# A change to a kernel

A Trainium2 kernel in raw Bass. Each change is traced through the code before it is run; then its result is given, and at the end why.

## The inputs

From the reference program:

~~~python
D_MODEL = 2048
BATCH = 1
SEQ = 256
DEPTH = 1
D_MIX = D_MODEL
C_CONV = D_MIX // 2
HEAD_DIM = 64
N_HEADS = (D_MIX - C_CONV) // HEAD_DIM
N_KV = 2
GROUP = N_HEADS // N_KV
ATTN_W = N_HEADS * HEAD_DIM
KV_W = N_KV * HEAD_DIM
CONV_WIDTH = 31
WINDOW = 128
BLOCK = 128
LN_EPS = 1e-5
NEG_INF = -1e30
DEEPNORM_ALPHA = (2 * DEPTH) ** 0.25
DEEPNORM_BETA = (8 * DEPTH) ** -0.25
SPLIT_SIZES = (C_CONV, C_CONV, C_CONV, ATTN_W, KV_W, KV_W, ATTN_W)
D_IN = sum(SPLIT_SIZES)
SPLIT_POINTS = tuple(int(p) for p in np.cumsum(SPLIT_SIZES)[:-1])
MEM_LEN = 256
EPS = 1e-6
NEG = -1e30
BIG = 1e30
NSA_HEADS = 8
NSA_KV_HEADS = 2
NSA_GROUP = NSA_HEADS // NSA_KV_HEADS
NSA_DK = 128
NSA_DV = 128
CMP_LEN = 32
CMP_STRIDE = 16
CMP_HIDDEN = 256
SEL_BLOCK = 64
SEL_TOP = 16
WINDOW_2 = 512
NSA_QBLOCK = 64
GLA_HEADS = 4
GLA_DK = 128
GLA_DV = 256
GLA_GATE_RANK = 16
GLA_GATE_NORM = 16.0
GLA_CHUNK = 64
D_MIX_2 = NSA_HEADS * NSA_DV + GLA_HEADS * GLA_DV
MEM_HEADS = 4
MEM_DH = 128
def setup_inputs(seed=0):
    out = dict(first_inputs(seed))
    for name, value in second_inputs(seed + 1).items():
        if name != "x":
            out[name + "_2"] = value
    return out
def setup_inputs(seed=0):
    import zlib
    import numpy as np
    out = dict(_drawn_inputs(seed))
    spreads = {}
    factors = {'b_in': 7.48,
     'conv_b': 6.968,
     'conv_ln_g': 2.712,
     'conv_ln_b': 8.0,
     'sinks': 8.0,
     'g_q_2': 2.92,
     'g_kc_2': 7.798,
     'g_ks_2': 5.559,
     'g_kw_2': 5.297,
     'b_gk_2': 3.714,
     'g_gla_out_2': 3.132,
     'g_cross_2': 8.0,
     'g_mem_2': 8.0,
     'g_cq_2': 8.0,
     'g_ck_2': 8.0,
     'g_ffn_2': 8.0}
    for name, (base, spread) in spreads.items():
        noise = np.random.default_rng([zlib.crc32(name.encode()), seed]).standard_normal(out[name].shape)
        drawn = base * np.exp(spread * noise) if base else spread * noise
        out[name] = jnp.asarray(drawn.astype(out[name].dtype))
    for name, factor in factors.items():
        out[name] = (out[name] * factor).astype(out[name].dtype)
    return out
~~~

## The kernel

This version passes the check below. Parts that the changes do not touch are left out, as marked.

~~~python
from contextlib import ExitStack
import concourse.bass as bass
from concourse import mybir
P = 128
ALU = mybir.AluOpType
ACT = mybir.ActivationFunctionType
F32 = mybir.dt.float32
F32R = mybir.dt.float32r
I32 = mybir.dt.int32
U8 = mybir.dt.uint8
AX_X = mybir.AxisListType.X
T = 256
TT = T // P
D = 2048
KT = D // P
NG = 512
STEP = 2
CHUNK = 4
LEAD = 3
# ... lines 20 to 25 left out
KVH = 2
# ... lines 27 to 30 left out
QH = 8
DK = 128
NCMP = (T - 32) // 16 + 1
# ... lines 34 to 36 left out
MH = 4
# ... lines 38 to 43 left out
def stack_kernel(nc, a, out):
    w_in, w_out, w_in2, w_out2 = a["w_in"][0], a["w_out"][0], a["w_in_2"][0], a["w_out_2"][0]
    groups = []
    def group(name, w, col, n, kt=KT, k0=0):
        groups.append(dict(name=name, w=w, col=col, n=n, kt=kt, k0=k0))
    for name, col, n in (("cm0", 0, 512), ("cm1", T, 512),
# ... lines 50 to 52 left out
                         ("ga0", 2 * C, 512), ("ga1", 2 * C + 512, 512)):
# ... lines 54 to 59 stand in the diff
                         ("lr1", 4904, 512), ("lr2", 5416, 256)):
# ... lines 61 to 67 stand in the diff
        group(f"co{j}", a["w_co_2"][0], NG * j, NG, kt=4)
    PARTS = ((0, 6), (6, 5))
    for part, (g0, n) in enumerate(PARTS):
# ... lines 71 to 79 left out
    G = {g["name"]: g for g in groups}
# ... lines 81 to 85 left out
    for g in groups:
        for c in range(g["kt"] // CHUNK):
# ... lines 88 to 90 left out
            src = g["w"].rearrange("(k p) n -> p k n", p=P)[:, k:k + CHUNK, g["col"]:g["col"] + g["n"]]
# ... lines 92 to 106 left out
    with ExitStack() as ctx:
        def sem(name):
            return ctx.enter_context(nc.semaphore(name))
# ... lines 110 to 112 left out
        ctx.enter_context(nc.sbuf_tensor("fence", [P, (nc.sbuf_usable_end - BASE) // 4 - 16], F32))
        at0 = BASE / KIB
        def put(name, kib, shape, dt=F32):
            return place(name, at0 + kib, shape, dt)
# ... lines 117 to 120 left out
        aH = put("aH", 80, [P, KT, T], F32R)
        aL = put("aL", 96, [P, KT, T], F32R)
# ... lines 123 to 131 left out
        ident = const("ident", [P, P])
        ones = const("ones", [P, T])
        NCOL = 101
        cols = const("cols", [P, 197])
# ... lines 136 to 150 left out
        ps_g = [[ctx.enter_context(nc.psum_tensor(f"ps_g{p}{t}", [P, NG], F32)) for t in range(TT)]
                for p in range(2)]
        ps_m = [ctx.enter_context(nc.psum_tensor(f"ps_m{i}", [P, NG], F32)) for i in range(4)]
# ... lines 154 to 159 left out
        s_free = [sem(f"pair{p}_evacuated") for p in range(2)]
# ... lines 161 to 167 left out
        s_xl = sem("operand_lo")
# ... lines 169 to 186 left out
        def pair_of(g):
            return g["i"] % 2
        def evacuated(e, g, later=None):
            e.wait_ge(s_free[pair_of(g)], TT * (g["i"] // 2 + 1) + plus(later, TT))
        def psum_ready(e, g, later=None):
# ... lines 192 to 198 stand in the diff
            builds[f"gu{j}"] = (unit_at, 2)
# ... lines 200 to 203 left out
        def build_pe(pe, name, src, before=None, only=None, later=None):
            u0, n = builds[name]
            turn = UNITS_GU if name.startswith("gu") else 4
            for u in (range(n) if only is None else only):
                if u0 + u >= turn:
                    pe.wait_ge(s_xl, u0 + u - turn + 1 + plus(later, UNITS_GU))
                    if before is not None:
                        before(u)
                elif before is not None:
                    before(u)
                for k in range(2):
                    for t in range(TT):
                        last = pe.transpose(build_bank(name, u)[:, (2 * k + t) * P:(2 * k + t + 1) * P],
                                            src(2 * u + k, t), ident[:])
                last.then_inc(s_xt, 1)
        def build_act(act, name, dst, gain=None, before=None, only=None, later=None, offset=None):
            u0, n = builds[name]
            for u in (range(n) if only is None else only):
                act.wait_ge(s_xt, u0 + u + 1 + plus(later, UNITS_GU))
                if before is not None:
                    before(u)
                bank = build_bank(name, u)
                if gain is None:
                    act.copy(dst(2 * u, 2).rearrange("p k t -> p (k t)"), bank[:]).then_inc(s_xh, 1)
                else:
                    for k in range(2):
                        dst_k, src_k = dst(2 * u + k, 1).rearrange("p k t -> p (k t)"), bank[:, k * T:(k + 1) * T]
                        if offset is None:
                            last = act.activation(dst_k, src_k, ACT.Copy, scale=gain(2 * u + k))
                        else:
                            last = act.activation(dst_k, src_k, ACT.Identity, scale=gain(2 * u + k),
                                                  bias=offset(2 * u + k))
                    last.then_inc(s_xh, 1)
        def build_dve(dve, name, dst_hi, dst_lo, gain=None, only=None, later=None):
            u0, n = builds[name]
            for u in (range(n) if only is None else only):
                dve.wait_ge(s_xh, u0 + u + 1 + plus(later, UNITS_GU))
                bank = build_bank(name, u)
                if gain is None:
                    dve.tensor_tensor(dst_lo(2 * u, 2).rearrange("p k t -> p (k t)"), bank[:],
                                      dst_hi(2 * u, 2).rearrange("p k t -> p (k t)").bitcast(F32),
                                      ALU.subtract).then_inc(s_xl, 1)
                else:
                    for k in range(2):
                        last = dve.scalar_tensor_tensor(
                            out=dst_lo(2 * u + k, 1).rearrange("p k t -> p (k t)"), in0=bank[:, k * T:(k + 1) * T],
                            scalar=gain(2 * u + k), in1=dst_hi(2 * u + k, 1).rearrange("p k t -> p (k t)").bitcast(F32),
                            op0=ALU.mult, op1=ALU.subtract)
                    last.then_inc(s_xl, 1)
        def built(name, k_tiles_done):
            return builds[name][0] + k_tiles_done // 2
        def A(buf, k0=0):
            return lambda k, n: buf[:, k0 + k:k0 + k + n, :]
# ... lines 257 to 262 left out
        def gemm(pe, g, j, opH, opL, before=None, later=None):
            s = g["s0"] + j
            if j == 0 and g["i"] >= 2:
                pe.wait_ge(s_free[pair_of(g)], TT * (g["i"] // 2) + plus(later, TT))
            if before is not None:
                before(j)
            pe.wait_ge(s_hi, s + 1 + plus_steps(later))
            pe.wait_ge(s_lo, s + 1 + plus_steps(later))
            n = g["n"]
            for k in range(STEP):
                wh = step_view(hi, s)[:, k * n:(k + 1) * n]
                wl = step_view(lo, s)[:, k * n:(k + 1) * n]
                kk = STEP * j + k
                first, final = kk == 0, kk == g["kt"] - 1
                for t in range(TT):
                    dst = ps_g[pair_of(g)][t][:, :n]
                    xh = opH(kk, 1)[:, 0, t * P:(t + 1) * P]
                    xl = opL(kk, 1)[:, 0, t * P:(t + 1) * P]
                    pe.matmul(dst, xh, wh, start=first, stop=False)
                    pe.matmul(dst, xh, wl, start=False, stop=False)
                    last = pe.matmul(dst, xl, wh, start=False, stop=final)
            last.then_inc(s_used, 1)
        def gemm_T(pe, g, j, before=None):
# ... lines 286 to 304 left out
        def split_hi(act, s, later=None):
            if s >= n_steps:
                return
            if s == 0:
                act.wait_ge(s_first, 32)
            else:
                wait_raw(act, chunk_of_step[s], later)
            if s >= NSLOT:
                act.wait_ge(s_used, s - NSLOT + 1 + plus_steps(later))
            act.copy(step_view(hi, s), raw_view(s)).then_inc(s_hi, 1)
# ... lines 315 to 353 left out
        CB, CLG, CLB, GM, GC, GME, GF, BGK, GQ, GKC, GKS, GKW, GCQ, GCK = (
# ... lines 355 to 388 left out
        s_ycl = sem("y_conv_lo")
# ... lines 390 to 442 left out
        var_ln = stat[:, 0:2]
# ... lines 444 to 450 left out
        ss_parts = stat[:, 29:33].rearrange("p (a t) -> p a t", a=2)
# ... lines 452 to 461 stand in the diff
        cqT = put("cqT", 124, [P, MH, T])
        sS3 = put("sS3", 128, [P, MH, TT, T])
        pT3 = put("pT3", 136, [P, MH, TT, TT, P])
# ... lines 465 to 471 left out
        ss_m, ss_x2, ss_x3, colcq = st3[:, 0:2], st3[:, 2:4], st3[:, 4:6], st3[:, 6:7]
        ss_ck, ss_cq = st3[:, 8:16], st3[:, 16:24]
        mx3, den3 = st2[:, 0:8].rearrange("p (u t) -> p u t", t=2), st2[:, 8:16].rearrange("p (u t) -> p u t", t=2)
        s_ckr = sem("cross_keys_ready")
# ... lines 476 to 482 left out
        s_sqs = sem("squares_scratch")
# ... lines 484 to 491 left out
        s_t2c = sem("bank0_copied")
# ... lines 493 to 519 left out
        s_y2n = sem("nsa_rows_ready")
# ... lines 521 to 526 stand in the diff
        def _(sp):
            def load(c, src=None, later=None):
                ch = chunks[c]
                if c >= NRAW:
                    old = chunks[c - NRAW]
                    if old["step"] is None:
                        sp.wait_ge(s_direct, old["direct"] + 1)
                    else:
                        sp.wait_ge(s_lo, old["step"] + 2 + plus_steps(later))
                dst = raw[:, c % NRAW, :ch["k"] * ch["n"]].rearrange("p (k n) -> p k n", k=ch["k"])
                if "halves" in ch:
                    for ks, landed in (((0, STEP), s_first), ((STEP, CHUNK), s_raw[0])) if c == 0 else (
                            ((0, CHUNK), s_raw[c % NRAW]),):
                        for h in range(2):
                            sp.dma_start(dst[:, slice(*ks), h * T:(h + 1) * T], ch["halves"][h][:, slice(*ks), :]
                                         ).then_inc(landed, 16)
                else:
# ... lines 544 to 551 stand in the diff
                    sp.dma_start(w_gk2[:], a["w_gk2_2"][0]).then_inc(s_p2, 16)
                    for i, w in enumerate(("w_ck2_2", "w_cv2_2")):
                        sp.dma_start(w_c2[:, i], a[w][0].rearrange("(k p) n -> p k n", p=P)).then_inc(s_p2, 16)
# ... lines 555 to 558 left out
                if g is not None and g["name"] in bias_groups and c == g["c0"]:
# ... lines 560 to 562 left out
                    if i >= 5:
                        sp.wait_ge(bias_used, i - 4)
# ... lines 565 to 568 left out
                if g is not None and g["name"] in ("wo0", "wo1") and c == g["c0"]:
                    i = int(g["name"][2])
                    sp.wait_ge(s_pv, HEADS)
# ... lines 572 to 604 left out
        def _(pool):
# ... lines 606 to 652 left out
            pool.dma_start(sinks[:], a["sinks"][0].partition_broadcast(P)).then_inc(s_par, 16)
# ... lines 654 to 660 stand in the diff
        KT_AT = after_kv + 2
# ... lines 662 to 670 left out
        def _(pe):
            pe.wait_ge(s_pool, 2)
            def x_T(us):
                build_pe(pe, "x", lambda k, t: x[:, t, k * P:(k + 1) * P],
                         lambda u: pe.wait_ge(s_x[u // 2], 16), only=us)
            x_T([0, 1])
            def param_columns():
                pe.wait_ge(s_par, N_PAR)
                pe.wait_ge(s_xl, built("x", KT))
# ... lines 680 to 762 left out
            for g in groups[:11]:
                for j in range(g["ns"]):
# ... lines 765 to 776 left out
                    if p - 1 in GATE:
                        h = GATE.index(p - 1)
                        build_pe(pe, "yattn", lambda k, t: q_sb[:, t, k * P:(k + 1) * P], before_y,
                                 only=range(2 * h, 2 * h + 2))
# ... lines 781 to 788 left out
            def before_wo(g):
                def wait(j):
                    if g["name"] == "wo0":
                        if j < 4:
                            pe.wait_ge(s_xl, built("yattn", 2 * j + 2))
                        else:
                            pe.wait_ge(s_ycl, j - 3)
                return wait
            def y_operand(first, second):
                return lambda k, n: first[:, k:k + n, :] if k < 8 else second[:, k - 8:k - 8 + n, :]
# ... lines 799 to 808 stand in the diff
                    pe.wait_ge(s_t2c, t2[0])
                if isinstance(ready, str):
                    evacuated(pe, G[ready])
                elif ready is not None:
                    pe.wait_ge(s_t2s, ready)
            def unit_end(last):
                last.then_inc(s_t2, 1)
                t2[0] += 1
# ... lines 817 to 976 left out
            def before_y2(u):
# ... lines 978 to 980 left out
                    pe.wait_ge(s_goc, 4)
# ... lines 982 to 994 stand in the diff
                    if here in compress_after:
# ... lines 996 to 1008 left out
                    if here == ("nwin", 0):
                        pe.wait_ge(s_t2c, t2[0])
# ... lines 1011 to 1040 left out
                    if g["name"] == "lr2" and 1 <= j <= 4:
# ... lines 1042 to 1057 stand in the diff
                if u >= 2:
# ... lines 1059 to 1072 left out
            def pv3(u):
# ... lines 1074 to 1078 left out
                for t in range(TT):
                    for m in range(TT):
# ... lines 1081 to 1115 stand in the diff
                        scores3(j - 2)
# ... lines 1117 to 1125 left out
            for g in groups[35:39]:
                for j in range(g["ns"]):
                    if g["name"] == "co0" and j == 1:
                        oc_T(1)
                    gemm(pe, g, j, A(ocH), A(ocL),
                         (lambda j: pe.wait_ge(s_xl, built("oc", 2 * j + 2))) if g["name"] == "co0" else None)
# ... lines 1132 to 1135 left out
            def hidden_T(j, later=None):
                def before(u):
# ... lines 1138 to 1161 left out
        def _(act):
# ... lines 1163 to 1197 left out
            def probs_copy(u, h):
# ... lines 1199 to 1202 left out
                act.copy(pT[:, h, :], ps_m[2][:, 0:3 * P]).then_inc(s_pTc, 1)
# ... lines 1204 to 1209 left out
            def part_copy(i):
                act.wait_ge(s_lns, 2 * i + 1)
                act.copy(ln_part[:], ps_m[1][:, 0:T]).then_inc(s_lnp, 1)
            def conv_silu(q):
                act.wait_ge(s_lnx, q + 1)
                for c in (2 * q, 2 * q + 1):
                    last = act.activation(cT[:, c, :], cT[:, c, :], ACT.Silu, scale=cols[:, CLG + c:CLG + c + 1],
                                          bias=cols[:, CLB + c:CLB + c + 1])
                last.then_inc(s_lny, 1)
# ... lines 1219 to 1224 stand in the diff
                    here = (g["name"], j)
# ... lines 1226 to 1270 left out
                    if p == LN + 8:
                        conv_hi(1)
# ... lines 1273 to 1279 stand in the diff
                act.wait_ge(s_var, roots[0] + 1)
                act.activation(ap, ap, ACT.Sqrt).then_inc(s_sqrt, 1)
                roots[0] += 1
            t2 = [0]
            def bank0(*copies):
                act.wait_ge(s_t2, t2[0] + 1)
                for out_, in_, scale in copies:
# ... lines 1287 to 1295 stand in the diff
                act.wait_ge(s_xn, 4 + part)
                for t in range(TT):
                    if part or t:
                        act.wait_ge(s_act, 2 * part + t)
# ... lines 1300 to 1306 stand in the diff
                act.wait_ge(s_direct, 4 * (i + 1))
                act.copy(hid[:, i * T:(i + 1) * T], ps_m[3 - i][:, 0:T]).then_inc(s_hid, 1)
# ... lines 1309 to 1312 left out
            def exps2(u):
                act.wait_ge(s_sm2, u + 1)
                act.activation(sS2[:, u % 2, 0:P], sS2[:, u % 2, 0:P], ACT.Exp, bias=mx2[:, u, 0:1],
                               accum_out=den2[:, u, 0:1])
                act.activation(sS2[:, u % 2, P:], sS2[:, u % 2, P:], ACT.Exp, bias=mx2[:, u, 1:2],
                               accum_out=den2[:, u, 1:2]).then_inc(s_exp2, 1)
            def probs2_copy(u):
# ... lines 1320 to 1322 left out
                act.copy(pT2[:, u % 2, :], ps_m[3][:, 0:3 * P]).then_inc(s_pTc2, 1)
# ... lines 1324 to 1347 left out
            def nsa_squares(n):
                t, h = divmod(n, QH)
                if n == 0:
                    act.wait_ge(s_yn2, 2 * QH)
                    act.wait_ge(s_t2c, t2[0])
                if n == QH:
                    act.wait_ge(s_nsq, 1)
                last = act.activation(stg2[:, h // 4, (h % 4) * DK:(h % 4 + 1) * DK], yn[:, t, h, :], ACT.Square,
                                      accum_out=ss_n[:, n:n + 1])
                if h == QH - 1:
                    last.then_inc(s_nsq, 1)
            def gla_squares(i):
                t, hp = divmod(i, 2)
                act.wait_ge(s_goc, i + 1)
                for h in range(2):
                    last = act.activation(sc8[:, t, 2 * hp + h, :], yg[:, t, 2 * hp + h, :], ACT.Square,
                                          accum_out=ss_g[:, 4 * t + 2 * hp + h:4 * t + 2 * hp + h + 1])
                last.then_inc(s_gsq, 1)
# ... lines 1366 to 1377 stand in the diff
                        row_squares(1, 3 * NG, D)
                        root(ss)
                    if here == ("nq0", 3):
                        heads2(kcT, 0, None)
                        heads2(vcT, 0, None)
# ... lines 1383 to 1388 stand in the diff
                        hid_copy(0)
                    if here == ("nslc", 1):
                        root(ss_q[:, 1])
                        act.wait_ge(s_t2, t2[0] + 1)
                        act.activation(hidTk[:, :, 0:2 * NCMP],
                                       ps_m[0][:, 0:64].rearrange("p (a b) -> p a b", a=2)[:, :, 0:2 * NCMP],
                                       ACT.Silu).then_inc(s_t2c, 1)
# ... lines 1396 to 1409 left out
                    if here == ("nwin", 5):
                        act.wait_ge(s_c2v, HIDTV_CLEARED)
                        act.wait_ge(s_t2, t2[0] + 1)
                        for hk in range(2):
                            for kv in range(KVH):
                                src = ps_m[0][:, hk * 32 + kv * NCMP:hk * 32 + (kv + 1) * NCMP]
# ... lines 1416 to 1465 left out
            evacuated(act, G["lr1"])
            evacuated(act, G["lar0"])
# ... lines 1468 to 1491 stand in the diff
                    last = act.activation(sS3[:, u, t, :], ps_m[2 * (u % 2)][:, t * T:(t + 1) * T], ACT.Exp,
                                          scale=ss_cq[:, t * MH + u:t * MH + u + 1], bias=mx3[:, u, t:t + 1],
                                          accum_out=den3[:, u, t:t + 1])
                last.then_inc(s_exp3, 1)
# ... lines 1496 to 1518 stand in the diff
                        root(ss_cq)
# ... lines 1520 to 1572 left out
        def _(dve):
            def link(ins):
                n_dve[0] += 1
                ins.then_inc(s_dve, 1)
                dve.wait_ge(s_dve, n_dve[0])
            split_to = [0]
            def keep_up(p):
                for q in range(split_to[0], p + LEAD + 1):
                    split_lo(dve, q)
                    split_to[0] = q + 1
# ... lines 1583 to 1715 left out
            for p in range(8, LN + 11):
# ... lines 1717 to 1756 left out
                    conv_lo(2)
# ... lines 1758 to 1766 stand in the diff
                    last = dve.scalar_tensor_tensor(out=x[:, t, c], in0=x[:, t, c], scalar=ALPHA, in1=b,
# ... lines 1768 to 1773 stand in the diff
                    dve.tensor_tensor(x[:, t, c], x[:, t, c], ps_g[pair_of(g)][t][:], ALU.add
                                      ).then_inc(s_free[pair_of(g)], 1)
# ... lines 1776 to 1784 left out
            def rooted(ap):
                roots[0] += 1
                dve.wait_ge(s_sqrt, roots[0])
# ... lines 1788 to 1793 stand in the diff
                for t in range(TT):
                    last = dve.scalar_tensor_tensor(out=x[:, t, c0:c1], in0=x[:, t, c0:c1], scalar=mean_ln[:, t:t + 1],
                                                    in1=ln_rows[:, 0, c0:c1], op0=ALU.subtract, op1=ALU.mult)
                link(last)
                for t in range(TT):
                    last = dve.scalar_tensor_tensor(out=x[:, t, c0:c1], in0=x[:, t, c0:c1], scalar=var_ln[:, t:t + 1],
                                                    in1=ln_rows[:, 1, c0:c1], op0=ALU.mult, op1=ALU.add)
# ... lines 1801 to 1820 stand in the diff
            variance(ss, D)
            rooted(ss)
# ... lines 1823 to 1825 left out
            def evac_rows(name, dst, a0=0, a1=None):
                g = G[name]
                psum_ready(dve, g)
                for t in range(TT):
                    take(g, t, dst(t), a0, a1 or g["n"]).then_inc(s_free[pair_of(g)], 1)
# ... lines 1831 to 1834 left out
            def q_rows(i):
                evac_rows(f"nq{i}", lambda t: nq[:, t, 4 * i:4 * i + 4, :].rearrange("p h d -> p (h d)"))
                rows = nq[:, :, 4 * i:4 * i + 4, :]
                sums = ss_q[:, i].rearrange("p (t h) -> p t h", t=TT)
# ... lines 1839 to 1846 left out
            def kv_rows(i, name, v_):
                g = G[name]
                psum_ready(dve, g)
                for t in range(TT):
                    take(g, t, stg2[:, t, 0:T], 0, T)
                    take(g, t, v_[:, t, :], T, 2 * T).then_inc(s_free[pair_of(g)], 1)
                evacuated(dve, g)
                rows = stg2[:, :, 0:T].rearrange("p t (h d) -> p t h d", h=KVH)
                sums = ss_k[:, i].rearrange("p (t h) -> p t h", t=TT)
# ... lines 1856 to 1858 left out
                rooted(ss_k[:, i])
                dve.tensor_tensor(rows, rows, sums.unsqueeze(3).to_broadcast([P, TT, KVH, DK]),
# ... lines 1861 to 1866 stand in the diff
            dve.tensor_reduce(fold[:], ident[:].rearrange("p (a b) -> p b a", b=32), AX_X, ALU.add)
            dve.memset(pc[:], 0.0).then_inc(s_t2s, 1)
            keep_up(G["nq0"]["s0"] + 4)
            dve.wait_ge(s_t2c, 2)
# ... lines 1871 to 2091 left out
            def residual(name, later=None):
                g = G[name]
                j = int(name[-1])
                psum_ready(dve, g, later)
# ... lines 2096 to 2125 stand in the diff
                for t in range(TT):
# ... lines 2127 to 2139 stand in the diff
            head_squares(cqn[:], scr4[:], ss_cq.rearrange("p (t h) -> p t h", t=TT))
            variance(ss_cq, DK)
# ... lines 2142 to 2153 left out
            for t in range(TT):
                dve.tensor_scalar(cvn[:, t, :], ps_g[pair_of(g)][t][:], ss_m[:, t:t + 1], None,
                                  ALU.mult).then_inc(s_free[pair_of(g)], 1)
# ... lines 2157 to 2230 left out
~~~

## The check

Each version is built for the chip and then run in the instruction-level simulator with its race detector on. The run must end, and the outputs must be finite and agree with the reference within bounds. A version can fail by a data race, a semaphore race, a deadlock, NaN or inf, wrong values, a read of memory that it has not written, or a refusal by the build. The simulator fills memory that was never written with NaN and refuses most reads of bytes that still belong to an earlier tile. The race detector takes semaphore waits and drains, with what follows from them, as order. Queue order serves between TensorE's matmuls and transposes, except in the row-tile case below; on another engine it does not order a compute instruction's write after an earlier compute instruction's read, whatever the distance. It also counts as data races, when nothing orders them, two engines on one PSUM bank and 32-partition quadrant, reads included; two matmuls from different row tiles of one tiling mode into one bank and quadrant; and two Pool instructions in which different Q7 cores both read or both write the same 16 partitions, the cores being counted from each operand's start partition. A wait on an engine's compute instruction covers its earlier compute instructions. Most reads of SBUF or PSUM bytes last written under another tensor's name are refused, padding included.

## Change 1, to the kernel above

~~~diff
--- before.py
+++ after.py
@@ -54,6 +54,7 @@
         group(name, w_in, col, n)
     for j in range(4):
         group(f"wo{j}", w_out, NG * j, NG)
+    group("mk", a["w_ck_2"][0], 0, NG)
     for name, col, n in (("ncmp", 1024, 512), ("nq0", 0, 512), ("nq1", 512, 512), ("nslc", 1536, 512),
                          ("nwin", 2048, 512), ("glq0", 2560, 280), ("lq1", 2840, 256),
                          ("lar0", 4632, 272), ("lk", 3096, 512), ("lv0", 3608, 512), ("lv1", 4120, 512),
@@ -61,7 +62,6 @@
         group(name, w_in2, col, n)
     for j in range(4):
         group(f"w2o{j}", w_out2, NG * j, NG)
-    group("mk", a["w_ck_2"][0], 0, NG)
     group("mq", a["w_cq_2"][0], 0, NG)
     group("mv", a["w_cv_2"][0], 0, NG)
     for j in range(4):
@@ -192,7 +192,7 @@
             e.wait_ge(s_used, g["s0"] + g["ns"] + plus_steps(later))
         builds = {}
         unit_at = 0
-        for name, n in (("x", 8), ("yattn", 4), ("h", 8), ("y2", 16 // 2), ("mem", 8), ("hq", 8), ("oc", 2), ("hf", 8)):
+        for name, n in (("x", 8), ("yattn", 4), ("mem", 8), ("h", 8), ("y2", 16 // 2), ("hq", 8), ("oc", 2), ("hf", 8)):
             builds[name] = (unit_at, n)
             unit_at += n
         for j in range(FF // NG):
@@ -452,10 +452,14 @@
         memn = put("memn", 128, [P, TT, D])
         mH = put("mH", 144, [P, KT, T], F32R)
         mL = put("mL", 181.75, [P, KT, T], F32R)
-        sq_m = put("sq_m", 120, [P, D])
-        ckn = put("ckn", 197.75, [P, TT, MH, DK])
+        sq_mem = put("sq_mem", 80, [P, D])
+        keysH = put("keysH", 144, [P, KT, T], F32R)
+        keysL = [put("keysL0", 160, [P, 8, T], F32R), put("keysL1", 112, [P, 8, T], F32R)]
+        keys = put("keys", 132, [P, TT, MH * DK])
+        sq_m = put("sq_m", 128, [P, D])
+        ckn = put("ckn", 112, [P, TT, MH, DK])
         cvn = put("cvn", 201.75, [P, TT, MH * DK])
-        cqn = put("cqn", 112, [P, TT, MH, DK])
+        cqn = put("cqn", 197.75, [P, TT, MH, DK])
         scr4 = put("scr4", 116, [P, TT, MH, DK])
         ocn = put("ocn", 116, [P, TT, MH, DK])
         ckT = put("ckT", 120, [P, MH, T])
@@ -521,6 +525,14 @@
         s_y2g = sem("gla_rows_ready")
         s_rl = sem("gla_gate_ready")
         s_mem = sem("mem_landed")
+        s_kept = sem("memory_operand_stored")
+        s_kkept = sem("memory_keys_stored")
+        s_back = sem("memory_operand_and_keys_back")
+        kept_hi = nc.dram_tensor("kept_hi", (P, KT, T), F32R, kind="Internal").ap()
+        kept_lo = nc.dram_tensor("kept_lo", (P, KT, T), F32R, kind="Internal").ap()
+        kept_keys = nc.dram_tensor("kept_keys", (P, TT, MH * DK), F32, kind="Internal").ap()
+        def keys_lo(k, n):
+            return keysL[k // 8][:, k % 8:k % 8 + n, :]
         conv_units = 8 * TAPS
         n_dve = [0]
         @block.sync
@@ -544,8 +556,8 @@
                     sp.dma_start(dst, ch["src"] if src is None else src).then_inc(s_raw[c % NRAW], 16)
             for c, ch in enumerate(chunks[:G["fg0"]["c0"]]):
                 g = ch["group"]
-                if g is not None and g["name"] == "w2o2" and c == g["c0"]:
-                    sp.wait_ge(s_xl, built("y2", KT))
+                if g is not None and g["name"] == "wo2" and c == g["c0"]:
+                    sp.wait_ge(s_ycl, 4)
                     sp.dma_start(memn[:], a["mem_2"][0].rearrange("(t p) d -> p t d", p=P)).then_inc(s_mem, 16)
                 if g is not None and g["name"] == "nq1" and c == g["c0"]:
                     sp.wait_ge(bias_used, 4)
@@ -654,7 +666,20 @@
             pool.dma_start(bgate[:], a["b_nsa_gate_2"][0].partition_broadcast(P)).then_inc(s_par, 16)
             pool.memset(hT[:, :, 0:TAPS - 1], 0.0).then_inc(s_pad, 1)
             window_mask()
+            pool.wait_ge(s_xl, built("mem", KT))
+            pool.dma_start(kept_hi, keysH[:]).then_inc(s_kept, 16)
+            for h in range(2):
+                pool.dma_start(kept_lo[:, 8 * h:8 * h + 8, :], keysL[h][:]).then_inc(s_kept, 16)
             layer_two_constants()
+            evacuated(pool, G["mk"])
+            pool.dma_start(kept_keys, keys[:]).then_inc(s_kkept, 16)
+            pool.wait_ge(s_kept, 48)
+            pool.wait_ge(s_kkept, 16)
+            pool.wait_ge(s_xl, built("y2", KT))
+            pool.dma_start(ckn[:].rearrange("p t h d -> p t (h d)"), kept_keys).then_inc(s_back, 16)
+            pool.wait_ge(s_back, 16)
+            pool.dma_start(mH[:], kept_hi).then_inc(s_back, 16)
+            pool.dma_start(mL[:], kept_lo).then_inc(s_back, 16)
         WINDOW_CONSTS = 7
         POOL_CONSTS = 19
         after_kv = G["kv"]["s0"] + 8
@@ -799,10 +824,17 @@
             for g in groups[11:15]:
                 for j in range(g["ns"]):
                     gemm(pe, g, j, y_operand(yaH, aH[:, 8:]), y_operand(yaL, aL[:, 8:]), before_wo(g))
+                    u = g["s0"] + j - G["wo2"]["s0"] - 4
+                    if 0 <= u < 8:
+                        build_pe(pe, "mem", lambda k, t: memn[:, t, k * P:(k + 1) * P],
+                                 lambda u: pe.wait_ge(s_mem, 16), only=[u])
             def h_T(us):
                 build_pe(pe, "h", lambda k, t: x[:, t, k * P:(k + 1) * P],
                          lambda u: pe.wait_ge(s_xn, u + 1 if u < 2 else u // 2 + 2), only=us)
-            h_T([0, 1])
+            for j in range(G["mk"]["ns"]):
+                gemm(pe, G["mk"], j, A(keysH), keys_lo, lambda j: pe.wait_ge(s_xl, built("mem", 2 * j + 2)))
+                if j in (3, 6):
+                    h_T([j // 3 * 2 - 2, j // 3 * 2 - 1])
             t2 = [0]
             def unit_begin(ready=None):
                 if t2[0] >= 1:
@@ -982,13 +1014,13 @@
                 if u == 4:
                     pe.wait_ge(s_y2g, 1)
             lq1 = G["lq1"]["s0"]
-            for g in groups[15:28]:
+            for g in groups[16:29]:
                 for j in range(g["ns"]):
                     gemm(pe, g, j, A(aH), A(aL),
                          (lambda j: pe.wait_ge(s_xl, built("h", 2 * j + 2))) if g["name"] == "ncmp" else None)
                     here = (g["name"], j)
-                    if g["name"] == "ncmp" and j in (0, 2, 4):
-                        h_T([j + 2, j + 3])
+                    if g["name"] == "ncmp" and j in (1, 3):
+                        h_T([j + 3, j + 4])
                     if here == ("nq0", 2):
                         stg_heads(0, 1)
                         stg_heads(2, 1)
@@ -1042,16 +1074,31 @@
                         gla_out(j - 1)
                     if g["name"] == "lr2" and j in y2_units:
                         build_pe(pe, "y2", y2_src, before_y2, only=y2_units[j])
-            for g in groups[28:32]:
+            def hq_T(u):
+                evacuated(pe, G[f"w2o{u // 2}"])
+                build_pe(pe, "hq", lambda k, t: x[:, t, k * P:(k + 1) * P], only=[u])
+            def cross_T(buf, h, rows=None):
+                unit_begin()
+                if rows is None:
+                    pe.wait_ge(s_ckr, 1)
+                else:
+                    evacuated(pe, G[rows])
+                for i, (hh, t) in enumerate([(hh, t) for hh in (h, h + 1) for t in range(TT)]):
+                    last = pe.transpose(ps_m[0][:, i * P:(i + 1) * P], buf[:, t, hh, :], ident[:])
+                unit_end(last)
+            hq_at = {("w2o2", 1): 0, ("w2o2", 2): 1, ("w2o2", 6): 2, ("w2o2", 7): 3}
+            for g in groups[29:33]:
                 for j in range(g["ns"]):
                     gemm(pe, g, j, y_operand(y2H, aH[:, 8:]), y_operand(y2L, aL[:, 8:]),
                          (lambda j: pe.wait_ge(s_xl, built("y2", 2 * j + 2))) if g["name"] == "w2o0" else None)
                     if g["name"] == "w2o0" and j in gla_units:
                         build_pe(pe, "y2", y2_src, before_y2, only=gla_units[j])
-                    u = g["s0"] + j - G["w2o2"]["s0"] - 4
-                    if 0 <= u < 8:
-                        build_pe(pe, "mem", lambda k, t: memn[:, t, k * P:(k + 1) * P],
-                                 lambda u: pe.wait_ge(s_mem, 16), only=[u])
+                    if (g["name"], j) in hq_at:
+                        hq_T(hq_at[g["name"], j])
+                    if (g["name"], j) == ("w2o3", 5):
+                        pe.wait_ge(s_xl, built("hq", 8))
+                        cross_T(ckn, 0)
+                        cross_T(ckn, 2)
             def scores3(u):
                 if u == 0:
                     pe.wait_ge(s_t2c, t2[0])
@@ -1081,35 +1128,20 @@
                         last = pe.matmul(ps_m[1 + u % 2][:, t * P:(t + 1) * P], pT3[:, u, t, m, :],
                                          cvn[:, m, u * DK:(u + 1) * DK], start=(m == 0), stop=(m == TT - 1))
                 last.then_inc(s_pv3, 1)
-            def cross_T(buf, h, rows=None):
-                unit_begin()
-                if rows is None:
-                    pe.wait_ge(s_ckr, 1)
-                else:
-                    evacuated(pe, G[rows])
-                for i, (hh, t) in enumerate([(hh, t) for hh in (h, h + 1) for t in range(TT)]):
-                    last = pe.transpose(ps_m[0][:, i * P:(i + 1) * P], buf[:, t, hh, :], ident[:])
-                unit_end(last)
-            for g in groups[32:35]:
+            for g in groups[33:35]:
                 for j in range(g["ns"]):
-                    op = (aH, aL) if g["name"] == "mq" else (mH, mL)
-                    before = None
-                    if g["name"] == "mk":
-                        before = lambda j: pe.wait_ge(s_xl, built("mem", 2 * j + 2))
                     if g["name"] == "mq":
-                        before = lambda j: pe.wait_ge(s_xl, built("hq", 2 * j + 2))
-                    gemm(pe, g, j, A(op[0]), A(op[1]), before)
+                        gemm(pe, g, j, A(aH), A(aL), lambda j: pe.wait_ge(s_xl, built("hq", 2 * j + 2)))
+                    else:
+                        pe.wait_ge(s_back, 48)
+                        gemm(pe, g, j, A(mH), A(mL))
                     here = (g["name"], j)
-                    if g["name"] == "mk":
-                        def before_hq(u):
-                            if u == 0:
-                                evacuated(pe, G["w2o3"])
-                                evacuated(pe, G["w2o2"])
-                        build_pe(pe, "hq", lambda k, t: x[:, t, k * P:(k + 1) * P], before_hq, only=[j])
-                    if here == ("mq", 6):
+                    if here == ("mq", 0):
+                        pe.wait_ge(s_t2c, t2[0])
+                    if g["name"] == "mq" and j < 4:
+                        hq_T(4 + j)
+                    if here == ("mq", 7):
                         pe.wait_ge(s_xl, built("hq", KT))
-                        cross_T(ckn, 0)
-                        cross_T(ckn, 2)
                     if here in (("mv", 0), ("mv", 1)):
                         cross_T(cqn, 2 * j, "mq")
                     if here in (("mv", 2), ("mv", 4)):
@@ -1219,6 +1251,12 @@
             def conv_hi(q):
                 act.wait_ge(s_lng, q + 1)
                 act.copy(aH[:, 8 + 2 * q:10 + 2 * q, :], cT[:, 2 * q:2 * q + 2, :]).then_inc(s_ych, 1)
+            def col(c):
+                return cols[:, c:c + 1]
+            def squares(src, sums, scratch, count, ts=range(TT)):
+                for t in ts:
+                    act.activation(scratch, src[:, t, :], ACT.Square, accum_out=sums[:, t:t + 1]).then_inc(s_sqs, 1)
+                    act.wait_ge(s_sqs, count + t + 1)
             for g in groups[:15]:
                 for j in range(g["ns"]):
                     p = g["s0"] + j
@@ -1273,7 +1311,12 @@
                         conv_hi(2)
                     if p == LN + 9:
                         conv_hi(3)
-                    if here == ("wo3", 4):
+                    u = p - G["wo2"]["s0"] - 5
+                    if 0 <= u < 8:
+                        build_act(act, "mem", A(keysH), lambda k: col(GME + k), only=[u])
+                    if u == 3:
+                        squares(memn, ss_m, sq_mem[:], 0)
+                    if here == ("wo3", 5):
                         act.activation(idle_root[:], ones[:, 0:8], ACT.Sqrt)
             roots = [0]
             def root(ap):
@@ -1287,9 +1330,6 @@
                     last = act.copy(out_, in_) if scale is None else act.activation(out_, in_, ACT.Copy, scale=scale)
                 last.then_inc(s_t2c, 1)
                 t2[0] += 1
-            def col(c):
-                return cols[:, c:c + 1]
-            root(var_ln)
             def h_hi(us):
                 build_act(act, "h", A(aH), lambda k: col(GM + k), only=us)
             def row_squares(part, c0, c1):
@@ -1300,7 +1340,12 @@
                     last = act.activation(sq_row[:, c0:c1], x[:, t, c0:c1], ACT.Square,
                                           accum_out=ss_parts[:, part, t:t + 1])
                     last.then_inc(s_act, 1)
-            h_hi([0, 1])
+            for j in range(G["mk"]["ns"]):
+                split_hi(act, G["mk"]["s0"] + j + LEAD)
+                if j == 0:
+                    root(var_ln)
+                if j in (4, 7):
+                    h_hi([j // 3 * 2 - 2, j // 3 * 2 - 1])
             def heads2(dst, h, scale):
                 bank0((dst[:, h:h + 2, :].rearrange("p h t -> p (h t)"), ps_m[0][:], scale))
             def hid_copy(i):
@@ -1366,12 +1411,19 @@
             def y2_hi(us):
                 build_act(act, "y2", y2_hi_at, lambda k: col(GNS) if k < 8 else col(GGL + k % 2), only=us)
             lq1 = G["lq1"]["s0"]
-            for g in groups[15:28]:
+            def take_keys():
+                g = G["mk"]
+                psum_ready(act, g)
+                for t in range(TT):
+                    act.copy(keys[:, t, :], ps_g[pair_of(g)][t][:]).then_inc(s_free[pair_of(g)], 1)
+            for g in groups[16:29]:
                 for j in range(g["ns"]):
                     split_hi(act, g["s0"] + j + LEAD)
                     here = (g["name"], j)
-                    if g["name"] == "ncmp" and j in (0, 2, 4):
+                    if g["name"] == "ncmp" and j in (2, 4):
                         h_hi([j + 2, j + 3])
+                    if here == ("ncmp", 3):
+                        take_keys()
                     if here == ("ncmp", 5):
                         row_squares(0, 0, 3 * NG)
                     if here == ("ncmp", 6):
@@ -1383,6 +1435,7 @@
                     if here == ("nq1", 1):
                         root(ss_q[:, 0])
                     if here == ("nq1", 5):
+                        act.wait_ge(s_kkept, 16)
                         heads2(nqT, 0, colq)
                         heads2(nqT, 2, colq)
                     if here == ("nq1", 7):
@@ -1468,24 +1521,25 @@
             act.activation(rl[:, :, 0:768], rl[:, :, 0:768], ACT.Silu)
             evacuated(act, G["lr2"])
             act.activation(rl[:, :, 768:], rl[:, :, 768:], ACT.Silu).then_inc(s_rl, 1)
-            def squares(src, sums, scratch, count, ts=range(TT)):
-                for t in ts:
-                    act.activation(scratch, src[:, t, :], ACT.Square, accum_out=sums[:, t:t + 1]).then_inc(s_sqs, 1)
-                    act.wait_ge(s_sqs, count + t + 1)
-            for g in groups[28:32]:
+            def hq_hi(u):
+                build_act(act, "hq", A(aH), lambda k: col(GC + k), only=[u])
+            hq_at = {("w2o2", 2): 0, ("w2o2", 3): 1, ("w2o2", 7): 2, ("w2o3", 0): 3,
+                     ("mq", 1): 4, ("mq", 2): 5, ("mq", 3): 6, ("mq", 4): 7}
+            for g in groups[29:33]:
                 for j in range(g["ns"]):
                     split_hi(act, g["s0"] + j + LEAD)
                     if g["name"] == "w2o0" and j in gla_units:
                         y2_hi(gla_units[j])
-                    u = g["s0"] + j - G["w2o2"]["s0"] - 5
-                    if 0 <= u < 8:
-                        build_act(act, "mem", A(mH), lambda k: col(GME + k), only=[u])
-                    if u == 0:
-                        squares(memn, ss_m, sq_m[:], 0)
-            build_act(act, "mem", A(mH), lambda k: col(GME + k), only=list(range(g["s0"] + 7 - G["w2o2"]["s0"] - 4, 8)))
-            root(ss_m)
-            evacuated(act, G["w2o3"])
-            evacuated(act, G["w2o2"])
+                    here = (g["name"], j)
+                    if here in hq_at:
+                        hq_hi(hq_at[here])
+                    if here == ("w2o2", 4):
+                        root(ss_m)
+                    if here == ("w2o3", 2):
+                        root(ss_ck)
+                    if here == ("w2o3", 6):
+                        heads2(ckT, 0, col(GCK))
+                        heads2(ckT, 2, col(GCK))
             def exps3(u):
                 act.wait_ge(s_sm3, u + 1)
                 for t in range(TT):
@@ -1496,23 +1550,18 @@
             def probs3_copy(u):
                 act.wait_ge(s_pt3, u + 1)
                 act.copy(pT3[:, u].rearrange("p t m q -> p (t m q)"), ps_m[3][:]).then_inc(s_pTc3, 1)
-            for g in groups[32:35]:
+            for g in groups[33:35]:
                 for j in range(g["ns"]):
                     split_hi(act, g["s0"] + j + LEAD)
                     here = (g["name"], j)
-                    if g["name"] == "mk" and j >= 1:
-                        build_act(act, "hq", A(aH), lambda k: col(GC + k), only=[j - 1])
-                    if here in (("mk", 1), ("mk", 4)):
+                    if here in hq_at:
+                        hq_hi(hq_at[here])
+                    if here in (("mq", 2), ("mq", 5)):
+                        evacuated(act, G["w2o2"])
+                        evacuated(act, G["w2o3"])
                         squares(x, ss_x2, sq_m[:], 2, [j // 4])
-                    if here == ("mk", 7):
+                    if here == ("mq", 7):
                         root(ss_x2)
-                    if here == ("mq", 0):
-                        build_act(act, "hq", A(aH), lambda k: col(GC + k), only=[7])
-                    if here == ("mq", 3):
-                        root(ss_ck)
-                    if here == ("mq", 7):
-                        heads2(ckT, 0, col(GCK))
-                        heads2(ckT, 2, col(GCK))
                     if here in (("mv", 1), ("mv", 2)):
                         heads2(cqT, 2 * j - 2, colcq)
                     if here == ("mv", 2):
@@ -1758,9 +1807,14 @@
                 if p == LN + 10:
                     conv_lo(3)
                 conv_share(p)
+            def mem_lo(u):
+                build_dve(dve, "mem", A(keysH), keys_lo, lambda k: cols[:, GME + k:GME + k + 1], only=[u])
             for j in range(4):
                 g = G[f"wo{j}"]
                 c = slice(j * NG, (j + 1) * NG)
+                for u in range(5) if j == 3 else ():
+                    keep_up(g["s0"] + u)
+                    mem_lo(3 + u)
                 keep_up(g["s0"] + 4)
                 b = bias_slot(dve, g["name"])
                 for t in range(TT):
@@ -1768,6 +1822,9 @@
                                                     op0=ALU.mult, op1=ALU.add)
                 last.then_inc(bias_used, 1)
                 dve.wait_ge(bias_used, j + 1)
+                for u in range(3) if j == 2 else ():
+                    keep_up(g["s0"] + 5 + u)
+                    mem_lo(u)
                 keep_up(g["s0"] + 7)
                 psum_ready(dve, g)
                 for t in range(TT):
@@ -1788,6 +1845,8 @@
                 link(dve.reciprocal(ap, ap))
             def variance(ap, n, eps=EPS):
                 dve.tensor_scalar(ap, ap, 1.0 / n, eps, ALU.mult, ALU.add).then_inc(s_var, 1)
+            first = G["mk"]["s0"]
+            keep_up(first)
             rooted(var_ln)
             dve.wait_ge(s_lnr, 32)
             def layer_norm_rows(c0, c1):
@@ -1801,20 +1860,24 @@
                 last.then_inc(s_xn, 1)
             def h_lo(us):
                 build_dve(dve, "h", A(aH), A(aL), lambda k: cols[:, GM + k:GM + k + 1], only=us)
-            first = G["ncmp"]["s0"]
             layer_norm_rows(0, T)
+            keep_up(first + 1)
             layer_norm_rows(T, NG)
+            keep_up(first + 2)
+            layer_norm_rows(NG, 2 * NG)
+            keep_up(first + 3)
             h_lo([0, 1])
-            layer_norm_rows(NG, 2 * NG)
-            keep_up(first)
+            keep_up(first + 5)
+            layer_norm_rows(2 * NG, 3 * NG)
+            keep_up(first + 6)
             h_lo([2, 3])
-            layer_norm_rows(2 * NG, 3 * NG)
-            keep_up(first + 1)
+            keep_up(first + 8)
+            layer_norm_rows(3 * NG, D)
+            keep_up(first + 9)
             h_lo([4, 5])
-            layer_norm_rows(3 * NG, D)
-            keep_up(first + 2)
+            keep_up(first + 11)
             h_lo([6, 7])
-            keep_up(first + 6)
+            keep_up(G["ncmp"]["s0"] + 6)
             link(dve.tensor_scalar(colq, cols[:, GQ:GQ + 1], float(DK) ** -0.5, None, ALU.mult))
             dve.wait_ge(s_act, 4)
             link(dve.tensor_tensor(ss, ss_parts[:, 0], ss_parts[:, 1], ALU.add))
@@ -1861,6 +1924,7 @@
                                   ALU.mult).then_inc(s_t2s, 1)
             keep_up(G["nq0"]["s0"])
             evac_rows("ncmp", lambda t: stg2[:, t, :])
+            dve.wait_ge(s_kept, 48)
             dve.memset(hidTv[:], 0.0).then_inc(s_c2v, 1)
             dve.memset(vc_bd[:], 0.0)
             dve.memset(kp[:], 0.0)
@@ -2096,30 +2160,8 @@
                 for t in range(TT):
                     c = x[:, t, bass.ds(j * NG + plus(later, 2 * NG), NG)]
                     dve.tensor_tensor(c, c, ps_g[pair_of(g)][t][:], ALU.add).then_inc(s_free[pair_of(g)], 1)
-            def mem_units(us):
-                build_dve(dve, "mem", A(mH), A(mL), lambda k: cols[:, GME + k:GME + k + 1], only=us)
-            keep_up(G["w2o1"]["s0"])
-            residual("w2o0")
-            keep_up(G["w2o2"]["s0"])
-            residual("w2o1")
-            for u in range(8):
-                keep_up(G["w2o2"]["s0"] + 5 + u)
-                if u == 3:
-                    residual("w2o2")
-                mem_units([u])
-            keep_up(G["w2o3"]["s0"] + 7)
-            residual("w2o3")
-            dve.wait_ge(s_sqs, 2)
-            variance(ss_m, D)
-            rooted(ss_m)
-            for u in range(8):
-                keep_up(G["mk"]["s0"] + 1 + u)
+            def hq_lo(u):
                 build_dve(dve, "hq", A(aH), A(aL), lambda k: cols[:, GC + k:GC + k + 1], only=[u])
-                if u == 5:
-                    dve.wait_ge(s_sqs, 4)
-                    variance(ss_x2, D)
-            rooted(ss_x2)
-            link(dve.tensor_scalar(colcq, cols[:, GCQ:GCQ + 1], float(DK) ** -0.5, None, ALU.mult))
             def cross_rows(name, scale, dst):
                 g = G[name]
                 psum_ready(dve, g)
@@ -2127,13 +2169,44 @@
                     dve.tensor_scalar(dst[:, t].rearrange("p h d -> p (h d)"), ps_g[pair_of(g)][t][:], scale[:, t:t + 1],
                                       None, ALU.mult).then_inc(s_free[pair_of(g)], 1)
                 evacuated(dve, g)
-            cross_rows("mk", ss_m, ckn)
+            keep_up(G["w2o1"]["s0"])
+            residual("w2o0")
+            keep_up(G["w2o2"]["s0"])
+            residual("w2o1")
+            keep_up(G["w2o2"]["s0"] + 2)
+            hq_lo(0)
+            dve.wait_ge(s_sqs, 2)
+            variance(ss_m, D)
+            keep_up(G["w2o2"]["s0"] + 3)
+            hq_lo(1)
+            keep_up(G["w2o2"]["s0"] + 5)
+            rooted(ss_m)
+            dve.wait_ge(s_back, 16)
+            for t in range(TT):
+                last = dve.tensor_scalar(ckn[:, t], ckn[:, t], ss_m[:, t:t + 1], None, ALU.mult)
+            link(last)
             head_squares(ckn[:], scr4[:], ss_ck.rearrange("p (t h) -> p t h", t=TT))
             variance(ss_ck, DK)
-            keep_up(G["mq"]["s0"] + 3)
+            keep_up(G["w2o2"]["s0"] + 7)
+            hq_lo(2)
+            keep_up(G["w2o3"]["s0"])
+            residual("w2o2")
+            hq_lo(3)
+            keep_up(G["w2o3"]["s0"] + 2)
             rooted(ss_ck)
             dve.tensor_tensor(ckn[:], ckn[:], ss_ck.rearrange("p (t h) -> p t h", t=TT).unsqueeze(3).to_broadcast(
                 [P, TT, MH, DK]), ALU.mult).then_inc(s_ckr, 1)
+            keep_up(G["w2o3"]["s0"] + 7)
+            residual("w2o3")
+            for u in range(4, 8):
+                keep_up(G["mq"]["s0"] + u - 3)
+                hq_lo(u)
+            keep_up(G["mq"]["s0"] + 6)
+            dve.wait_ge(s_sqs, 4)
+            variance(ss_x2, D)
+            link(dve.tensor_scalar(colcq, cols[:, GCQ:GCQ + 1], float(DK) ** -0.5, None, ALU.mult))
+            keep_up(G["mq"]["s0"] + 7)
+            rooted(ss_x2)
             keep_up(G["mv"]["s0"] - 1)
             cross_rows("mq", ss_x2, cqn)
             keep_up(G["mv"]["s0"] + 1)
~~~

### Trace

1. Hunks in order.
   - Group `mk` moves to index 15, after `wo3`. The mem builds move before h.
   - Placements: `sq_mem` 80, `keysH` 144, `keysL` 160 and 112, `keys` 132, `sq_m` 128, `ckn` 112, `cqn` 197.75.
   - New: `s_kept`, `s_kkept`, `s_back`, three Internal DRAM tensors and `keys_lo`.
   - SP: `memn` is loaded at `wo2`, behind `s_ycl` 4.
   - Pool: stores the operand and keys, reloads them after y2.
   - PE: mem transposes in `wo2`/`wo3`, an `mk` loop with h transposes, slices 16:29, 29:33 and 33:35, hq in `w2o2` and `mq`, and `cross_T(ckn)` at `w2o3`.
   - ACT: mem, `squares`, `take_keys`, hq, roots, an `s_kkept` wait.
   - DVE: `mem_lo`, a new LayerNorm/h schedule, an `s_kept` wait, hq and key normalisation.

2. Group numbers. Indices 0..14 end with `wo3` and `mk` is 15. `ncmp` to `lr2` is 13 groups, 16..28, matching `groups[16:29]`. `w2o` is 29..32, `mq` 33, `mv` 34, `co` 35..38. The slices fit.
   Is `s_free` still unambiguous with ACT incrementing it? `mk` uses pair 1. Its first gemm waits for 2*(15//2)=14, so `wo2` is evacuated. ACT then adds 2 after `psum_ready`, giving 16. `nq0`, index 17, waits for 16 before its first matmul. The increments are ordered.

3. Build counts. x takes 0..7, yattn 8..11, mem 12..19, h 20..27, y2 28..35, hq 36..43. PE issues them in that order. Mem, h, y2 and hq all have eight units, so the starts of later builds are unchanged.
   mem(u) is transposed at step `wo2`+4+u, written by ACT at `wo2`+5+u, and finished by DVE behind `keep_up` of that same step: three units in `wo2`, five in `wo3`. The last is `wo3`+4. DVE's split of step p+3 needs ACT's iteration p, which splits before building. No cycle is shown.

4. Bytes in layer one. `memn` is 2*2048*4 = 16 KiB, 128..144; `keysH` is 144..160; each `keysL` half is 8 KiB, 160..168 and 112..120. `sq_mem` is 8 KiB, 80..88.
   Does `sq_mem` strike the operand that `wo3` reads? Its part in `aH` is `aH[:, 8:]`, 88..96. Only the unused half of `aH` is written. `squares` waits `s_sqs` after each write, so the later ACT h writes are ordered.
   The SP load of `memn` waits `s_ycl` 4, a DVE increment after the last conv low half; `wo0` j=7 needs that same value, well before `wo2`. Owners of the old bytes at 112..168 are in left-out lines.

5. `mk` reads. `A(keysH)` and `keys_lo` are read behind `built("mem", 2*j+2)` = 12+j+1, so DVE and, through `s_xh`, ACT have written unit j. `keys_lo` with n=1 selects half k//8 and tile k%8; a build unit of two tiles never straddles halves, since 2u is even.

6. h schedule. PE runs units 0,1 after `mk` 3, 2,3 after `mk` 6, 4,5 after `ncmp` 1 and 6,7 after `ncmp` 3. ACT's expressions give j=4: [0,1] and j=7: [2,3], then `ncmp` 2 and 4.
   Does DVE wait early? `keep_up(first+3)` needs ACT's j=3; then `h_lo([0,1])` needs ACT j=4, whose split of `mk`+7 needs at most the use of `mk` 3 if four slots exist. PE has finished that.
   `keep_up(first+9)` precedes `h_lo([4,5])`, filled at ACT `ncmp` 2. `keep_up(first+11)` precedes `h_lo([6,7])`, filled at `ncmp` 4. Unit 27 waits `s_xl` 24, met after h units 0..3. `ncmp` 4 needs unit 4, already transposed. It advances.
   The ACT/DVE root order remains `var_ln`, then `ss`.

7. `take_keys` at `ncmp` 3 writes `keys`, 132..136, inside `memn`. PE's reads are over by `psum_ready`; ACT's own earlier reads were followed by `s_sqs` waits. Pool reads it after `evacuated(pool, G["mk"])`, which needs both copies.
   `nqT` waits `s_kkept` 16 before its copies. DVE waits `s_kept` 48 before `hidTv`. Whether other left-out second-layer buffers, or the `stg2` rows written before that wait, touch these bytes cannot be formed from printed lines.

8. Pool DMA. SBUF to DRAM and back is legal for the Pool queue. The Trainium skill's DMA page gives float32r destinations as casts, allowed only from GpSimd; all float32r copies here are on Pool. Re-rounding an already rounded value leaves it alone.
   That page also says two DMAs are not ordered by their queue. The code waits `s_kept` 48 and `s_kkept` 16 before any reload, all increments of those DMAs. DRAM write before read is closed.
   Can `s_back` 16 be met by a later load? The `ckn` load is followed by `pool.wait_ge(s_back, 16)`, and only then do the `mH` and `mL` loads issue. DVE's 16 means `ckn`; PE's 48 means all three.

9. Reload targets. Pool waits `s_xl` 36, which covers DVE's earlier work and through the build chain ACT and PE up to the last y2 transposes. `mH` and `mL` hold the addresses already rewritten during `w2o` by the former mem builds, so y2 operands do not live there.
   Does `ckn` at 112 or `scr4` at 116 strike `y2H`/`y2L`, which PE reads through `w2o3`? Formerly these bytes were first rewritten after `w2o3`. The placement of `y2H` and `y2L` is left out, so this is the open risk. The other operand half is `aH`/`aL`, ending at 112, which does not reach it.

10. hq. `hq_at` puts units 0..3 into `aH[:, :8]` in `w2o2`/`w2o3`; the gemms there read `aH[:, 8:]`. `hq_T(u)` waits `w2o{u//2}`, whose 512 columns are units 2i and 2i+1. Units 4..7 are transposed after `mq` 0..3, so PE has finished `w2o3` before the upper half is rewritten.
    DVE: `keep_up(w2o2+2)`, `hq_lo(0)`, `variance(ss_m)`; ACT's root is at `w2o2` 4. Then `keep_up(w2o2+5)` and `rooted`. The `ss_ck` and `ss_x2` roots follow in the same order on both.
    `mq` j=4 waits `s_xl` 41. DVE reaches `hq_lo(4)` after `keep_up(mq+1)`, with ACT's copy at `mq` 1. Closed.

11. Keys and banks. `cross_T(ckn)` uses `ps_m[0]` after `built("hq", 8)` = 40, when units 0..3 are consumed. ACT copies at `w2o3` 6; its split of `w2o3`+9 needs use through step 5, which PE did first. After `mq` 0, PE waits `s_t2c` before `hq_T(4)` can reuse a bank. `ckT` at 120..124 no longer meets `sq_m`, now 128..136. `sq_m` precedes `sS3` on ACT with `s_sqs` waits between.
    `cqn` begins at 197.75, exactly where `mL` ends.

12. No printed path fails. The riskiest access is the early `ckn` reload: storage, reuse and arrival are ordered by `s_kkept`, `s_xl` 36 and `s_back` 16, while its address against the left-out y2 operands remains unproved. A conflict there would be a race, but no printed line shows one. The forecast is a pass, with some doubt about hidden placements.

Verdict before the run: it passes the check (chance of passing: 69 in 100).

### Result

The version passed the check. It also gave the right result on a Trainium2 chip.

## Why change 1 passed

A near version failed with a semaphore race:

~~~text
SemaphoreRace: DVE (I-12766) waits for semaphore $203 memory_operand_and_keys_stored >= 48, which can be met by Pool (I-870) (incremented it to 16), Pool (I-871) (incremented it to 32), Pool (I-872) (incremented it to 48) and also by Pool (I-871) (incremented it to 32), Pool (I-872) (incremented it to 48), Pool (I-906) (incremented it to 64): on hardware the wait may pass after either.
~~~

From that version to this one:

~~~diff
--- before.py
+++ after.py
@@ -526,5 +526,6 @@
         s_rl = sem("gla_gate_ready")
         s_mem = sem("mem_landed")
-        s_kept = sem("memory_operand_and_keys_stored")
+        s_kept = sem("memory_operand_stored")
+        s_kkept = sem("memory_keys_stored")
         s_back = sem("memory_operand_and_keys_back")
         kept_hi = nc.dram_tensor("kept_hi", (P, KT, T), F32R, kind="Internal").ap()
@@ -672,6 +673,7 @@
             layer_two_constants()
             evacuated(pool, G["mk"])
-            pool.dma_start(kept_keys, keys[:]).then_inc(s_kept, 16)
-            pool.wait_ge(s_kept, 64)
+            pool.dma_start(kept_keys, keys[:]).then_inc(s_kkept, 16)
+            pool.wait_ge(s_kept, 48)
+            pool.wait_ge(s_kkept, 16)
             pool.wait_ge(s_xl, built("y2", KT))
             pool.dma_start(ckn[:].rearrange("p t h d -> p t (h d)"), kept_keys).then_inc(s_back, 16)
@@ -1434,5 +1436,5 @@
                         root(ss_q[:, 0])
                     if here == ("nq1", 5):
-                        act.wait_ge(s_kept, 64)
+                        act.wait_ge(s_kkept, 16)
                         heads2(nqT, 0, colq)
                         heads2(nqT, 2, colq)
~~~

The place most easily broken is DVE's early release of the operand bytes: `dve.wait_ge(s_kept, 48)` before `dve.memset(hidTv[:], 0.0)`. Three Pool stores, `kept_hi` and the two halves of `kept_lo`, add 16 each, so 48 must mean that all three landed. Here `s_kept` has no other increment, and the keys' store counts on `s_kkept`.

In the near version the keys' store also ended in `.then_inc(s_kept, 16)`. It was issued after `evacuated(pool, G["mk"])`, with no wait on the three earlier stores. The message lists I-870, I-871 and I-872 as one way to reach 48, and I-871, I-872 and I-906 as another. I-906, which brings the count to 64, is the keys' store, the only other increment of `s_kept` in that version, and the wait is the printed DVE line, DVE's only wait on `s_kept`. On the second path one operand store need not have completed.

The deciding rule is in the Trainium skill's DMA page and in the message: DMAs on one queue need not finish in order, so a shared count below their total cannot tell which of them landed unless a wait or an explicit drain orders them. `s_back` is shared safely for its low count, because `pool.wait_ge(s_back, 16)` stands before the later loads issue. The near version on a chip: not run.

The trace in hindsight. The forecast was right. Step 8 came nearest to the cause: it recounted `s_kept` 48 and `s_kkept` 16, cited the missing queue order, and asked of `s_back` which increments could meet a low count. That question was never put to DVE's `s_kept` wait, which step 7 only mentions. The recounted build starts (12, 20, 28, 36), `s_xl` 36, 40 and 41, and the `mL` end at 197.75 hold. Steps 4, 7 and 9 left placements open; the result settles that the checker found no conflict there. Steps 6 and 11 rest on four weight slots, a number in a left-out line.

To carry over. When a change stores several buffers by DMA and a reader waits for only some of them, count every increment of that semaphore that can be in flight before the wait. Give a later store its own semaphore, or have its issuer wait for the earlier count first, or order it after the reader's wait.
